# A change to a kernel

A Trainium2 kernel in raw Bass. Each change is traced through the code before it is run; then its result is given, and at the end why.

## The inputs

From the reference program:

~~~python
D_MODEL = 1024
BATCH = 1
SEQ = 512
DEPTH = 2
GRID_W = 64
CHUNK = 128
EPS = 1e-6
MIX_WIDTH = D_MODEL
RET_HEADS = 8
RET_DH = (MIX_WIDTH // 2) // RET_HEADS
RET_WIDTH = RET_HEADS * RET_DH
ROPE_BASE = 10000.0
NA_HEADS = 8
NA_DH = (MIX_WIDTH // 2) // NA_HEADS
NA_WIDTH = NA_HEADS * NA_DH
NA_WIN_R = 8
NA_WIN_C = 16
NA_QBLK = 16
AB_IN_DIM = 4 * RET_WIDTH + 3 * NA_WIDTH
SSD_INNER = 2 * D_MODEL
SSD_HEADDIM = 64
SSD_HEADS = SSD_INNER // SSD_HEADDIM
SSD_GROUPS = 4
SSD_HPG = SSD_HEADS // SSD_GROUPS
SSD_STATE = 128
SSD_CONV = 5
SSD_XBC = SSD_INNER + 2 * SSD_GROUPS * SSD_STATE
SSD_IN_DIM = SSD_INNER + SSD_XBC + 2 * SSD_HEADS
FFN_DIM = 2816
FFN_CONV = 3
N_EVEN = (DEPTH + 1) // 2
N_ODD = DEPTH // 2
CHUNK_2 = 64
N_MIXERS = 4
N_A = len(range(0, DEPTH, N_MIXERS))
N_B = len(range(1, DEPTH, N_MIXERS))
N_C = len(range(2, DEPTH, N_MIXERS))
N_D = len(range(3, DEPTH, N_MIXERS))
Q_BLOCK = 128
MLA_HEADS = 16
MLA_NOPE = 64
MLA_ROPE = 32
MLA_V = 64
def setup_inputs(seed=0):
    out = dict(first_inputs(seed))
    for name, value in second_inputs(seed + 1).items():
        if name != "x":
            out[name + "_2"] = value
    return out
def setup_inputs(seed=0):
    import zlib
    import numpy as np
    out = dict(_drawn_inputs(seed))
    spreads = {}
    factors = {'c_conv_b': 2.952,
     'norm_mix_2': 6.07,
     'norm_ffn_2': 3.682,
     'mla_q_norm_2': 8.0,
     'mla_kv_norm_2': 8.0,
     'mla_q_gain_2': 8.0,
     'mla_k_gain_2': 8.0,
     'mlstm_head_norm_2': 8.0}
    for name, (base, spread) in spreads.items():
        noise = np.random.default_rng([zlib.crc32(name.encode()), seed]).standard_normal(out[name].shape)
        drawn = base * np.exp(spread * noise) if base else spread * noise
        out[name] = __import__('jax').numpy.asarray(drawn.astype(out[name].dtype))
    for name, factor in factors.items():
        out[name] = (out[name] * factor).astype(out[name].dtype)
    return out
~~~

## The kernel

This version passes the check below. Parts that the changes do not touch are left out, as marked.

~~~python
import math
from contextlib import ExitStack
import numpy as np
import concourse.bass as bass
from concourse import mybir
F32 = mybir.dt.float32
F32R = mybir.dt.float32r
ALU = mybir.AluOpType
ACT = mybir.ActivationFunctionType
AX = mybir.AxisListType
P = 128
SEQ = 512
DM = 1024
KT = DM // P
NT = SEQ // P
EPS = 1e-6
HD = 64
BLOCK = 8 * P
RET_HEADS = 8
NA_HEADS = 8
GRID_W = 64
ROWS = SEQ // GRID_W
WIN_R, WIN_C, QBLK = 8, 16, 16
# ... lines 24 to 26 left out
MLA_HEADS, MLA_QK, MLA_NOPE, MLA_ROPE = 16, 96, 64, 32
# ... lines 28 to 37 left out
NEG = -1e30
# ... lines 39 to 42 left out
FIRST = {}
_at = 0
for _name, _n in STREAM:
    FIRST[_name] = _at
# ... lines 47 to 58 left out
TABLES = {"base": [("ident", P), ("ones", P)],
# ... lines 60 to 62 left out
TABLE_WORDS = {k: sum(n for _, n in v) for k, v in TABLES.items()}
RPB_READ = 48 * 15
# ... lines 65 to 97 left out
class At:
    def __init__(self, base, r=None, step=4):
        self.base, self.r, self.step = base, r, step
    def __add__(self, k):
        return At(self.base + k, self.r, self.step)
    def half(self):
        return At(self.base // 2, self.r, self.step // 2)
    def quarter(self):
        return At(self.base // 4, self.r, self.step // 4)
    def value(self, mult=1, plus=0):
        b = self.base * mult + plus
        return b if self.r is None else self.r * (self.step * mult) + b
def tiles(eng, lo, hi, group=4):
# ... lines 111 to 118 left out
def build(nc, A, stop=None):
    with ExitStack() as ctx:
        sems = {}
        def sem(name):
            if name not in sems:
                sems[name] = ctx.enter_context(nc.semaphore(name))
            return sems[name]
# ... lines 126 to 128 left out
        def place(name, n, dt=F32, at=None):
            if at is None:
                at = top[0]
                top[0] += (n + 7) // 8 * 8
            assert at + n <= words, (name, at, n, words)
            return nc.alloc_sbuf_tensor_at(name, [P, n], dt, offset=base_byte + 4 * at), at
        xT, _ = place("xT", KT * SEQ)
        wraw, w_at = place("wraw", 4 * BLOCK)
        wlo, _ = place("wlo", 4 * BLOCK, F32R, at=w_at)
        whi, _ = place("whi", 4 * BLOCK, F32R)
        hnhi, hn_at = place("hnhi", KT * SEQ, F32R)
        hnlo, _ = place("hnlo", KT * SEQ, F32R)
        ahi, a_at = place("ahi", 2 * SEQ, F32R)
        alo, _ = place("alo", 2 * SEQ, F32R)
        mT, m_at = place("mT", KT * SEQ)
# ... lines 144 to 150 stand in the diff
        over_hn, _ = place("over_hn", 2 * KT * SEQ, at=hn_at)
# ... lines 152 to 157 stand in the diff
        ident, ones = base_t[:, 0:P], base_t[:, P:2 * P]
        bank = [ctx.enter_context(nc.psum_tensor(f"bank{i}", [P, SEQ], F32)) for i in range(8)]
        def tile(m, lo=0, hi=P):
            if isinstance(m, At):
                if m.r is None:
# ... lines 163 to 166 left out
        def col(name, i=0, lo=0, hi=P):
            if isinstance(i, At):
                if i.r is not None:
                    return cols[lo:hi, bass.ds(i.value(1, COL[name]), 1)]
                i = i.base
            return cols[lo:hi, COL[name] + i:COL[name] + i + 1]
        def xt(m):
            return xT[:, m * SEQ:(m + 1) * SEQ]
        def mt(m):
            return mT[:, m * SEQ:(m + 1) * SEQ]
# ... lines 177 to 194 left out
        def ordered(name):
            steps = [0]
            def step(eng, instruction):
                steps[0] += 1
                instruction.then_inc(sem(name), 1)
                eng.wait_ge(sem(name), steps[0])
            return step
        act_order, dve_order = ordered("act_order"), ordered("dve_order")
        def extra(b):
            return 5 * PAIRS * sum(b >= FIRST[f"mlp_down{f}"] for f in range(2))
# ... lines 205 to 214 left out
                sp.wait_ge(sem("w_used"), i.value(1, -3))
# ... lines 216 to 230 left out
                    sp.wait_ge(sem("w_used"), i.value(1, -3))
# ... lines 232 to 240 left out
                    sp.wait_ge(sem("w_used"), i.value(1, extra(rest) - 3))
# ... lines 242 to 278 left out
        def act_split(act, i):
            if i.base >= NBLOCKS:
                return
            slot = i.base % 4
            act.wait_ge(sem(f"w_loaded{slot}"), i.quarter().value(16, 16))
            act.activation(whi[:, slot * BLOCK:(slot + 1) * BLOCK], wraw[:, slot * BLOCK:(slot + 1) * BLOCK],
                           ACT.Copy).then_inc(sem("w_hi"), 1)
        def act_split_quarter(act, i, q):
            at = i % 4 * BLOCK + q * 2 * P
            act.wait_ge(sem(f"w_loaded{i % 4}"), i // 4 * 16 + 16)
            ins = act.activation(whi[:, at:at + 2 * P], wraw[:, at:at + 2 * P], ACT.Copy)
            if q == 3:
                ins.then_inc(sem("w_hi"), 1)
        def dve_split_quarter(dve, i, q):
            at = i % 4 * BLOCK + q * 2 * P
            dve.wait_ge(sem("w_hi"), i + 1)
            ins = dve.tensor_tensor(wlo[:, at:at + 2 * P], wraw[:, at:at + 2 * P], whi[:, at:at + 2 * P], ALU.subtract)
            if q == 3:
                ins.then_inc(sem("w_lo"), 1)
        def dve_split(dve, i):
            if i.base >= NBLOCKS:
                return
            slot = i.base % 4
            dve.wait_ge(sem("w_hi"), i.value(1, 1 + extra(i.base)))
            dve.tensor_tensor(low_home(i), wraw[:, slot * BLOCK:(slot + 1) * BLOCK],
                              whi[:, slot * BLOCK:(slot + 1) * BLOCK], ALU.subtract).then_inc(sem("w_lo"), 1)
        def dve_split_half(dve, i, part):
            at = i.base % 4 * BLOCK + part * (BLOCK // 2)
            dve.wait_ge(sem("w_hi"), i.base + 1)
            ins = dve.tensor_tensor(wlo[:, at:at + BLOCK // 2], wraw[:, at:at + BLOCK // 2], whi[:, at:at + BLOCK // 2],
                                    ALU.subtract)
            if part:
                ins.then_inc(sem("w_lo"), 1)
        def low_home(i):
# ... lines 313 to 316 left out
            at = i.base % 4 * BLOCK
            return wlo[:, at:at + BLOCK]
        def w_parts(i, c, n=P):
            at = (i.base % 4) * BLOCK + c
            return whi[:, at:at + n], low_home(i)[:, c:c + n]
        def three(pe, out, w, a, start, stop):
            (wh, wl), (ah, al) = w, a
            pe.matmul(out, wh, ah, start=start, stop=False)
            pe.matmul(out, wh, al, start=False, stop=False)
            return pe.matmul(out, wl, ah, start=False, stop=stop)
        def hn_parts(k):
            return hnhi[:, k * SEQ:(k + 1) * SEQ], hnlo[:, k * SEQ:(k + 1) * SEQ]
        def act_exp_ln(act):
            act.preload_act_table_set("natural_log_exp_and_others")
        UP_OF = ["ab_in", "up0", "c_in", "up1", "mla_d", "mlp_up0", "ml_in", "mlp_up1"]
# ... lines 332 to 337 stand in the diff
        X_PIECES = (0, 2, 4)
        def act_norm(act, n):
            g, g0 = NORM_G[n]
            for m in range(KT):
                if n == 0:
                    if m == 0:
                        act.wait_ge(sem("moved0"), 32)
# ... lines 345 to 362 stand in the diff
                    act_split(act, At(FIRST[UP_OF[n]] + 2))
        def act_square(act, m):
# ... lines 365 to 371 stand in the diff
            for m in range(lo, hi):
                dve.wait_ge(sem("norm_sq"), 8 * n + m + 1)
                ins = dve.tensor_tensor(mt(0), mt(0), mt(m), ALU.add)
                if m < KT - 1:
                    dve_order(dve, ins)
                else:
                    ins.then_inc(sem("norm_added"), 1)
        def pe_norm_sum(pe, n):
            if n == 0:
                pe.wait_ge(sem("base_loaded"), 32)
            pe.wait_ge(sem("norm_added"), n + 1)
            pe.matmul(bank[4][:, :], ones, mt(0), start=True, stop=True).then_inc(sem("norm_sum"), 1)
# ... lines 384 to 422 left out
        def dve_scaled(dve, name, m, norm, out, done, scale=None, view=None, hi=P):
            wait_up(dve, name, m)
            if m.base == 0:
                dve.wait_ge(sem("norm_rstd"), norm + 1)
            src, by = bank[m.base % 4][0:hi, :], rstd[0:hi, :]
            if view:
                src, by = src.rearrange(view, r=ROWS), by.rearrange(view, r=ROWS)
            if scale is None:
                dve.tensor_tensor(out, src, by, ALU.mult).then_inc(sem(done), 1)
            else:
                dve.scalar_tensor_tensor(out=out, in0=src, scalar=scale, in1=by, op0=ALU.mult, op1=ALU.mult)\
                    .then_inc(sem(done), 1)
# ... lines 435 to 441 stand in the diff
            for lo, hi, read, more in segments:
                if more == TOKENS:
                    pe_tokens(pe, name, lo, read)
                    continue
                for m in tiles(pe, max(lo, first), hi):
                    i = m + b0
                    pe.wait_ge(sem("w_lo"), i.value(1, 1 + extra(b0)))
                    if read:
# ... lines 450 to 456 stand in the diff
                        between(pe, m.base)
        def pe_up_first(pe, b0, norm, lags):
            def weights(b):
                pe.wait_ge(sem("w_lo"), b0 + b + 1 + extra(b0))
            for s in range(KT + max(lags[-1], 1)):
                for b, lag in enumerate(lags):
                    if lag:
                        continue
                    if s < KT:
# ... lines 466 to 472 stand in the diff
                for b, lag in enumerate(lags):
                    k = s - max(lag, 1)
# ... lines 475 to 492 stand in the diff
                b = FIRST[name] + lo + i
                pe.wait_ge(sem("w_lo"), b + 1 + extra(FIRST[name]))
                for t in range(NT):
# ... lines 496 to 503 left out
                mm.then_inc(sem("w_used"), 1)
# ... lines 505 to 520 left out
        def wait_up(eng, name, m):
            eng.wait_ge(sem("w_used"), m.value(1, FIRST[name] + 1 + extra(FIRST[name])))
        def act_high(act, name, k):
            src, ready, _ = MIXERS[name]
            ready(act, k)
            if k.base >= 2:
                act.wait_ge(sem("w_used"), k.value(1, FIRST[name] - 1 + extra(FIRST[name])))
            c = (k.base % 2) * SEQ
            act.activation(ahi[:, c:c + SEQ], src(k), ACT.Copy).then_inc(sem("a_hi"), 1)
        def dve_low_part(dve, name, k):
            dve.wait_ge(sem("a_hi"), k.value(1, A0[name] + 1))
            c = (k.base % 2) * SEQ
            dve.tensor_tensor(alo[:, c:c + SEQ], MIXERS[name][0](k), ahi[:, c:c + SEQ], ALU.subtract).then_inc(sem("a_lo"), 1)
        def split_at(name, K, k):
            return k.r is not None or {"c_out": 2, "ml_out": 1}.get(name, 0) <= k.base < K - 1
        def act_down(act, name, K, begun):
            b0 = FIRST[name]
# ... lines 538 to 543 left out
        def dve_down(dve, name, K, begun):
            b0 = FIRST[name]
            for lo, hi in ((0, 4), (4, K - 2), (K - 2, K)):
                for k in tiles(dve, lo, hi):
# ... lines 548 to 551 left out
                    if split_at(name, K, k):
                        dve_split(dve, k + (b0 + 2))
                    if name == "ml_out" and k.r is None and k.base in (1, 3):
                        dve_ml_gate(dve, 2 + k.base // 3)
        def pe_down(pe, name, K, d, free):
            b0 = FIRST[name]
            order = BANKS_FREED.get(name, (4, 5, 6, 7, 0, 1, 2, 3))
            def part(k, m):
# ... lines 560 to 566 stand in the diff
                    pe.wait_ge(sem("w_lo"), k.value(1, b0 + 1 + extra(b0)))
                    for m in order if lo == 0 else range(KT):
                        if lo == 0:
# ... lines 570 to 590 stand in the diff
                    pe_ssd_total(pe, 3)
                if name == "ml_out" and (k, lo) == (1, 0):
                    pe_ml_total(pe, 3)
                pe_row(pe, name, k, lo, hi)
        def pe_row(pe, name, k, lo, hi):
            if lo == 0:
                pe.wait_ge(sem("a_lo"), A0[name] + k + 1)
                pe.wait_ge(sem("w_lo"), FIRST[name] + k + 1 + extra(FIRST[name]))
            for m in BANKS_FREED[name][lo:hi]:
                if k == 0:
                    MIXERS[name][2](pe, m)
                mm = pe_product(pe, name, At(k), m)
            if hi == KT:
                mm.then_inc(sem("w_used"), 1)
        def pe_product(pe, name, k, m):
            c = (k.base % 2) * SEQ
            return three(pe, bank[m][:, :], w_parts(k + FIRST[name], m * P), (ahi[:, c:c + SEQ], alo[:, c:c + SEQ]),
# ... lines 608 to 685 stand in the diff
                    wait_down(dve, name, K, d, m)
                    dve.tensor_tensor(xt(m), xt(m), bank[m][:, :], ALU.add).then_inc(sem("x_ready"), 1)
                if m >= 1 and d < 7:
                    dve_low(dve, d + 1, m - 1)
                if m == 3:
                    dve_split(dve, At(FIRST[name] + K + 1))
        D_OF = {"ab_out": (0, 8), "down0": (1, 22), "c_out": (2, 16), "down1": (3, 22),
                "mla_o": (4, 8), "mlp_down0": (5, 32), "ml_out": (6, 8), "mlp_down1": (7, 32)}
        A0 = {}
        taken = 0
        for name_, (_, k_) in D_OF.items():
# ... lines 697 to 704 left out
        def act_ffn_up(act, f):
            b0 = FIRST[f"up{f}"]
            for lo, hi in ((0, 4), (4, 40), (40, 44)):
                for m in tiles(act, lo, hi):
# ... lines 709 to 714 left out
                    if m.base >= 4:
                        act.wait_ge(sem("ffn_hidden"), m.half().value(1, 22 * f - 1))
                    act.activation(cbuf(m), ubuf(m), ACT.Identity, bias=col("fb", m + 44 * f),
                                   scale=col("fw", m + (132 * f + 44))).then_inc(sem("ffn_center"), 1)
# ... lines 719 to 721 left out
        def dve_ffn_up(dve, f):
            b0 = FIRST[f"up{f}"]
            for lo, hi in ((0, 4), (4, 40), (40, 44)):
                for m in tiles(dve, lo, hi):
# ... lines 726 to 738 left out
                    dve.scalar_tensor_tensor(out=c[:, 1:SEQ], in0=u[:, 0:SEQ - 1], scalar=col("fw", m + 132 * f),
                                             in1=c[:, 1:SEQ], op0=ALU.mult, op1=ALU.add).then_inc(sem("ffn_left"), 1)
# ... lines 741 to 778 left out
        def summed(f, what, n=None):
# ... lines 780 to 787 left out
        HALF_N = SEQ // 2
# ... lines 789 to 818 left out
                sp.wait_ge(sem("w_lo"), i - 3 + extra(i))
# ... lines 820 to 822 left out
                sp.wait_ge(sem("w_lo"), max(split(f, q, n) for q in ("a11", "a12", "a22")))
# ... lines 824 to 831 left out
            pool.wait_ge(sem("w_used"), used(f, "a11", PAIRS - 1))
# ... lines 833 to 847 left out
            def high(q, n):
                if n == 0 or (q, n) == ("a22", 1):
                    act.wait_ge(sem("w_used"), plain_used(f, {"a11": 4, "s1": 4, "a12": 5, "s2": 5, "s3": 2, "s4": 2, "a22": 3}[q]))
                else:
                    act.wait_ge(sem("w_used"), used(f, q, n - 2 if q == "a22" else n - 1))
                if q in SUM_AT:
                    act.wait_ge(sem("sum_dve"), summed(f, q, n))
                    src = sum_raw(q)
                else:
                    wait_block(act, f, n, q == "a22")
                    src = block_raw(f, n, q)
                act.activation(quarter_hi(f, q, n), src, ACT.Copy).then_inc(sem("w_hi"), 1)
            def copy_z(n):
                act.wait_ge(sem("w_used"), used(f, "a11", n))
# ... lines 862 to 870 left out
                act.wait_ge(sem("w_used"), used(f, "s4", n))
                act.activation(pair_tile(n, 0, 1), pair_bank(n, "w"), ACT.Relu).then_inc(sem("mlp_relu"), 1)
            def relu_x(n):
                act.wait_ge(sem("w_used"), used(f, "a12", n))
                act.activation(pair_tile(n, 0, 0), pair_bank(n, "x"), ACT.Relu)
            def relu_z(n):
                act.wait_ge(sem("w_used"), used(f, "a22", n))
                act.activation(pair_tile(n, 1, 0), pair_bank(n, "z"), ACT.Relu).then_inc(sem("mlp_relu"), 1)
            def copy_w(n):
                act.wait_ge(sem("w_used"), used(f, "s1", n))
# ... lines 881 to 934 left out
            act.wait_ge(sem("w_lo"), split(f, "s4", PAIRS - 1))
            act_high(act, f"mlp_down{f}", At(0))
            act_high(act, f"mlp_down{f}", At(1))
            act.wait_ge(sem("w_used"), used(f, "s2", PAIRS - 1))
# ... lines 939 to 944 left out
            act.wait_ge(sem("w_used"), used(f, "a22", PAIRS - 1))
# ... lines 946 to 977 left out
                    dve.wait_ge(sem("w_lo"), split(f, q, n - 1))
# ... lines 979 to 983 left out
            def low(q, n):
                dve.wait_ge(sem("w_hi"), split(f, q, n))
                src = sum_raw(q) if q in SUM_AT else block_raw(f, n, q)
                dve.tensor_tensor(quarter_low(q, n), src, quarter_hi(f, q, n), ALU.subtract).then_inc(sem("w_lo"), 1)
            def sum_w(n):
                dve.wait_ge(sem("w_used"), used(f, "s2", n))
# ... lines 990 to 992 left out
                dve.wait_ge(sem("w_used"), used(f, "s3", n))
# ... lines 994 to 1054 left out
                pe.wait_ge(sem("w_lo"), split(f, q, n))
# ... lines 1056 to 1072 left out
                mm.then_inc(sem("w_used"), 1)
# ... lines 1074 to 1140 left out
        def pe_softmax(pe, n0, items, soft, turned, turn_banks, first, before, hook, begun, part=None, turn_ahead=False):
# ... lines 1142 to 1198 left out
                                       scale=items[n]["scale"][e], accum_out=stat(1, n, e)).then_inc(sem("item_exp"), 1)
                hook(act, n)
        def dve_softmax(dve, n0, items, soft, ready, hook, part=None):
# ... lines 1202 to 1342 left out
        def rows(h):
            return (h % 2) * HD, (h % 2) * HD + HD
# ... lines 1345 to 1385 left out
            dve.wait_ge(sem("base_loaded"), 32)
# ... lines 1387 to 1401 left out
                act.wait_ge(sem("w_used"), FIRST["ab_in"] + 28)
# ... lines 1403 to 1509 left out
            pool.wait_ge(sem("w_used"), FIRST["ab_in"] + 28)
# ... lines 1511 to 1528 left out
            def between(pe, m):
                if m == 4:
                    pe_columns(pe, 0, bank[5])
# ... lines 1532 to 1551 left out
            def ready(dve, n):
                dve.wait_ge(sem("na_table"), 6 * (n // 4) + 6)
                if n == 1:
                    dve.wait_ge(sem("ret_valued"), 15)
# ... lines 1556 to 1631 left out
            def between(pe, m):
                pe_dt(pe, {6: 0, 8: 1, 12: 2}.get(m))
                if m >= 21:
                    pe_turn(pe, 0, m - 21)
# ... lines 1636 to 1704 left out
            dve.wait_ge(sem("w_used"), Z0 + j + 1)
# ... lines 1706 to 1787 left out
            def added(j):
                pool.wait_ge(sem("group_sq"), j + 1)
                if j % 4 >= 2:
                    pool.wait_ge(sem("squares_added"), j // 4 * 3 + j % 4 - 1)
                if j % 4:
                    pool.tensor_tensor(ssd_squares(1), ssd_squares(1), ssd_squares(0), ALU.add).then_inc(sem("squares_added"), 1)
# ... lines 1794 to 1846 left out
                    pe.wait_ge(sem("w_lo"), Z0 + j + 1)
# ... lines 1848 to 1852 left out
                    mm.then_inc(sem("w_used"), 1)
# ... lines 1854 to 1880 left out
            def square(j):
                act.wait_ge(sem("ssd_gated"), j + 1)
                if j % 4 == 1:
                    act.wait_ge(sem("group_sum"), j // 4)
                elif j:
                    act.wait_ge(sem("squares_added"), j // 4 * 3 + max(j % 4 - 1, 0))
                act.activation(ssd_squares(j), tile(XC + j), ACT.Square).then_inc(sem("group_sq"), 1)
# ... lines 1888 to 2017 left out
        RMS = [(0, 3, "qn", Q_RANK), (3, 5, "kvn", KV_RANK)]
# ... lines 2019 to 2070 left out
                dve.wait_ge(sem("w_used"), FIRST["mla_d"] + 6)
# ... lines 2072 to 2096 left out
            def between(pe, m):
                if m == 3:
                    pe_latent_sums(pe, 0)
# ... lines 2100 to 2112 left out
                eng.wait_ge(sem("w_used"), PROJ[i][0] + 1)
# ... lines 2114 to 2128 left out
                pe.wait_ge(sem("w_lo"), b + 1)
# ... lines 2130 to 2142 left out
                mm.then_inc(sem("w_used" if LAST[i] else "proj_done"), 1)
# ... lines 2144 to 2280 left out
        MLA_ITEMS = [mla_item(n) for n in range(32)]
# ... lines 2282 to 2371 left out
                                   scale=MLA_ITEMS[m]["scale"][e], accum_out=mla_stat(1, m, e)).then_inc(sem("item_exp"), 1)
# ... lines 2373 to 2477 left out
            def between(pe, m):
                pe_ml_gates(pe, {5: 0, 6: 1, 8: 2}.get(m))
                if m == 4:
                    pe_columns(pe, 6, bank[7][:, 256:260])
# ... lines 2482 to 2610 left out
                    pe.wait_ge(sem("w_lo"), i + 1 + extra(i))
# ... lines 2612 to 2615 left out
                    mm.then_inc(sem("w_used"), 1)
# ... lines 2617 to 2657 left out
            def root(h):
                act.wait_ge(sem("group_sum"), h + 1 + 4)
                act_rsqrt(act, ml_bank(h, 2)[:, :], ml_r(h), 1.0 / 256, EPS, "group_rstd")
# ... lines 2661 to 2762 left out
        def ml_ready(eng, k):
            eng.wait_ge(sem("ml_out"), k.value(1, 1))
# ... lines 2765 to 2777 left out
        def hidden(kind, base):
            def ready(eng, k):
                eng.wait_ge(sem(kind), k.value(1, base + 1))
# ... lines 2781 to 2791 left out
        MIXERS = {"ab_out": (ab_src, ab_ready, ab_free), "c_out": (ssd_src, ssd_ready, ssd_free),
# ... lines 2793 to 2799 left out
        POST = {0: ("mix_post", 0), 1: ("ffn_post", 0), 2: ("mix_post", 8), 3: ("ffn_post", 8)}
# ... lines 2801 to 2805 left out
            return 2
        def act_out(act, name):
            d, K = D_OF[name]
# ... lines 2809 to 2821 stand in the diff
            d, K = D_OF[name]
            pe_down(pe, name, K, d, MIXERS[name][2])
        block = ctx.enter_context(nc.Block())
        @block.sync
        def _(sp):
# ... lines 2827 to 2834 left out
            load_x(2)
            sp.dma_start(base_t[:, :], A["t_base"]).then_inc(sem("base_loaded"), 16)
# ... lines 2837 to 2843 stand in the diff
        def _(pool):
            for v, c in CONSTS.items():
# ... lines 2846 to 2848 left out
            pool.dma_start(arena[:, AB_T["blk64"]:AB_T["blk64"] + TABLE_WORDS["ab"]], A["t_ab"])\
                .then_inc(sem("tables_loaded"), 16)
# ... lines 2851 to 2864 stand in the diff
            pool_pairs(pool, 0)
            pool.wait_ge(sem("w_used"), used(0, "a22", PAIRS - 1))
            pool.dma_start(arena[:, ML_T["stepF"]:ML_T["stepF"] + TABLE_WORDS["step"]], A["t_step"])\
# ... lines 2868 to 2871 left out
        def _(act):
            act.dma_start(cols[:, 0:KT], A["cols"][:, 0:KT]).then_inc(sem("moved0"), 16)
            act_exp_ln(act)
            act.wait_ge(sem("consts"), 3)
# ... lines 2876 to 2881 stand in the diff
            act_exp_ln(act)
            act_out(act, "down0")
# ... lines 2884 to 2900 left out
        def _(dve):
# ... lines 2902 to 3029 left out
    rows = [rpb.reshape(NA_HEADS, -1)[:, s:s + RPB_READ] for s in (15 * (15 - c) + 7 - r for c in range(QBLK) for r in range(ROWS))]
# ... lines 3031 to 3046 left out
~~~

## The check

Each version is built for the chip and then run in the instruction-level simulator with its race detector on. The run must end, and the outputs must be finite and agree with the reference within bounds. A version can fail by a data race, a semaphore race, a deadlock, NaN or inf, wrong values, a read of memory that it has not written, or a refusal by the build. The simulator fills memory that was never written with NaN and refuses most reads of bytes that still belong to an earlier tile.

## Change 1, to the kernel above

~~~diff
--- before.py
+++ after.py
@@ -144,7 +144,7 @@
         rstd, _ = place("rstd", SEQ)
         sq, sq_at = place("sq", 2 * SEQ)
         cols, _ = place("cols", NCOLS)
-        base_t, _ = place("base_t", TABLE_WORDS["base"])
+        base_t, base_at = place("base_t", TABLE_WORDS["base"])
         stats, _ = place("stats", 32)
         arena_n = words - top[0]
         arena, arena_at = place("arena", arena_n)
@@ -152,6 +152,7 @@
         cq_parts, _ = place("cq_parts", 6 * SEQ, F32R, at=m_at)
         over_a, _ = place("over_a", 4 * SEQ, at=a_at)
         quarter_lo, _ = place("quarter_lo", 7 * QUARTER, F32R, at=arena_at + MLP_TILES * SEQ + 4 * 2 * QUARTER)
+        round_ones, _ = place("round_ones", P, F32R, at=base_at + P)
         odd_lo, _ = place("odd_lo", QUARTER, F32R, at=sq_at + QUARTER)
         tok_hi, _ = place("tok_hi", 4 * 2 * QUARTER, F32R, at=arena_at + MLP_TILES * SEQ)
         tok_lo, _ = place("tok_lo", 4 * 2 * QUARTER, F32R, at=m_at)
@@ -332,6 +333,7 @@
         NORM_G = [("mix_pre", 0), ("ffn_pre", 0), ("mix_pre", 8), ("ffn_pre", 8),
                   ("mix2", 0), ("ffn2", 0), ("mix2", 8), ("ffn2", 8)]
         POSTED = (1, 2, 3, 4)
+        ROWS_BEFORE = (0, 8, 24, 40, 56, 72, 80, 88)
         def act_rsqrt(act, src, dst, scale, eps, done, lo=0, hi=P, power=-0.5):
             act_order(act, act.activation(dst, src, ACT.Ln, bias=const(eps, lo, hi), scale=scale))
             act.activation(dst, dst, ACT.Exp, scale=power).then_inc(sem(done), 1)
@@ -345,18 +347,8 @@
                     elif m in X_PIECES:
                         act.wait_ge(sem(f"moved{X_PIECES.index(m)}"), 16)
                 else:
-                    if n in POSTED and m == 0:
-                        act.wait_ge(sem("post_unit"), 10 * n - 8)
-                        act.activation(hn_parts(0)[0][:, 0:HALF], xt(0)[:, 0:HALF], ACT.Copy, scale=col(g, g0))
-                    act.wait_ge(sem("x_ready"), 8 * (n - 1) + m + 1)
-                if n in POSTED and m == 0:
-                    act.activation(hn_parts(0)[0][:, HALF:SEQ], xt(0)[:, HALF:SEQ], ACT.Copy, scale=col(g, g0))\
-                        .then_inc(sem("norm_hi"), 1)
-                    act_square(act, 0)
-                    continue
+                    act.wait_ge(sem("x_ready"), 8 * (n - 5) + m + 1)
                 act.activation(hn_parts(m)[0], xt(m), ACT.Copy, scale=col(g, g0 + m)).then_inc(sem("norm_hi"), 1)
-                if n in POSTED:
-                    act_square(act, m)
                 if n == 0 and m == 1 or n > 4 and m == 2:
                     act_split(act, At(FIRST[UP_OF[n]] + 1))
                 if m == 5 and n > 4:
@@ -365,7 +357,7 @@
             act.activation(mt(m), xt(m), ACT.Square).then_inc(sem("norm_sq"), 1)
         def dve_low(dve, n, m):
             g, g0 = NORM_G[n]
-            dve.wait_ge(sem("norm_hi"), 8 * n + m + 1)
+            dve.wait_ge(sem("norm_hi"), ROWS_BEFORE[n] + m + 1)
             dve.scalar_tensor_tensor(out=hn_parts(m)[1], in0=xt(m), scalar=col(g, g0 + m), in1=hn_parts(m)[0],
                                      op0=ALU.mult, op1=ALU.subtract).then_inc(sem("hn_ready"), 1)
         def dve_norm_sum(dve, n, lo, hi):
@@ -435,7 +427,10 @@
         def pe_up(pe, name, norm, segments, between=None):
             b0 = FIRST[name]
             first = 3 if norm in POSTED else 2
-            pe_up_first(pe, b0, norm, (0, 0, 1) if norm in POSTED else (0, 3) if norm else (0, 2))
+            if norm in POSTED:
+                pe_up_halves(pe, b0, norm)
+            else:
+                pe_up_first(pe, b0, norm, (0, 3) if norm else (0, 2))
             if between:
                 for m in range(first):
                     between(pe, m)
@@ -450,7 +445,7 @@
                         pe.wait_ge(sem(read), m.value(1, more))
                     for k in range(KT):
                         mm = three(pe, bank[m.base % 4][:, :], w_parts(i, k * P), hn_parts(k), k == 0, k == KT - 1)
-                        if m.r is None and m.base == first and k == (1 if norm in POSTED else 3):
+                        if m.r is None and m.base == first and k == (4 if norm in POSTED else 3):
                             pe_norm_sum(pe, norm)
                     mm.then_inc(sem("w_used"), 1)
                     if between and m.r is None:
@@ -466,7 +461,7 @@
                         if s == 0:
                             weights(b)
                         if b == 0:
-                            pe.wait_ge(sem("norm_hi"), 8 * norm + s + 1)
+                            pe.wait_ge(sem("norm_hi"), ROWS_BEFORE[norm] + s + 1)
                         (wh, wl), high = w_parts(At(b0 + b), s * P), hn_parts(s)[0]
                         pe.matmul(bank[b][:, :], wh, high, start=s == 0, stop=False)
                         pe.matmul(bank[b][:, :], wl, high, start=False, stop=False)
@@ -475,18 +470,55 @@
                     if not 0 <= k < KT:
                         continue
                     if b == 0:
-                        pe.wait_ge(sem("hn_ready"), 8 * norm + k + 1)
+                        pe.wait_ge(sem("hn_ready"), ROWS_BEFORE[norm] + k + 1)
                     if lag:
                         if k == 0:
                             weights(b)
-                            if norm in POSTED:
-                                pe.wait_ge(sem("post_unit"), 10 * norm - 7 + b)
                         mm = three(pe, bank[b][:, :], w_parts(At(b0 + b), k * P), hn_parts(k), k == 0, k == KT - 1)
                     else:
                         mm = pe.matmul(bank[b][:, :], w_parts(At(b0 + b), k * P)[0], hn_parts(k)[1], start=False,
                                        stop=k == KT - 1)
                     if k == KT - 1:
                         mm.then_inc(sem("w_used"), 1)
+        LAG = 4
+        def pe_up_halves(pe, b0, norm):
+            d = norm - 1
+            def term(b, k, c, w, a, stop=False):
+                return pe.matmul(bank[b][:, c:c + HALF], w_parts(At(b0 + b), k * P)[w], hn_parts(k)[a][:, c:c + HALF],
+                                 start=k == 0 and w == 0 and a == 0, stop=stop)
+            def begin(b, i):
+                if i == 0:
+                    pe.wait_ge(sem("w_lo"), b0 + b + 1 + extra(b0))
+                pe.wait_ge(sem("post_unit"), 16 * d + 8 * i + b + 1)
+                pe.wait_ge(sem("post_sq"), squared(d, "raw", b))
+            for i, c in enumerate(HALVES):
+                for s in range(KT + LAG):
+                    if s < KT:
+                        pe.wait_ge(sem("norm_hi"), ROWS_BEFORE[norm] + 8 * i + s + 1)
+                        for b in range(2):
+                            if s == 0:
+                                begin(b, i)
+                            term(b, s, c, 0, 0)
+                            term(b, s, c, 1, 0)
+                    k = s - 1
+                    if 0 <= k < KT:
+                        pe.wait_ge(sem("hn_ready"), ROWS_BEFORE[norm] + 8 * i + k + 1)
+                        for b in range(2):
+                            mm = term(b, k, c, 0, 1, k == KT - 1)
+                            if i and k == KT - 1:
+                                mm.then_inc(sem("w_used"), 1)
+                    k = s - LAG
+                    if k >= 0:
+                        if k == 0:
+                            begin(2, i)
+                        if i == 0 and k == SUM_AT_ROW:
+                            pe_post_sum(pe, d, 1)
+                        term(2, k, c, 0, 0)
+                        term(2, k, c, 0, 1)
+                        mm = term(2, k, c, 1, 0, k == KT - 1)
+                if i:
+                    mm.then_inc(sem("w_used"), 1)
+        SUM_AT_ROW = 5
         TOKENS = "tokens"
         def pe_tokens(pe, name, lo, read):
             for i in range(4):
@@ -560,7 +592,7 @@
                 return pe_product(pe, name, k, m)
             if name in FIRST_ROWS:
                 pe_down_first(pe, name)
-            last = K - 1 if d < 4 else K - 2
+            last = K - 2
             for lo, hi in ((2, last),) if name in FIRST_ROWS else ((0, 1), (1, last)):
                 for k in tiles(pe, lo, hi):
                     pe.wait_ge(sem("a_lo"), k.value(1, A0[name] + 1))
@@ -570,21 +602,51 @@
                             free(pe, m)
                         mm = part(k, m)
                     mm.then_inc(sem("w_used"), 1)
-            skew = K - 1 - last
-            for s in range(KT + 2 * skew):
-                if s in (0, 2 * skew):
+            if d < 4:
+                pe_down_halves(pe, name, K, d)
+                return
+            for s in range(KT + 2):
+                if s in (0, 2):
                     k = last + (s > 0)
                     pe.wait_ge(sem("a_lo"), A0[name] + k + 1)
                     pe.wait_ge(sem("w_lo"), b0 + k + 1 + extra(b0))
-                if skew and s < KT:
+                if s < KT:
                     mm = part(At(K - 2), s)
                     if s == KT - 1:
                         mm.then_inc(sem("w_used"), 1)
-                if s >= 2 * skew:
-                    m = s - 2 * skew
+                if s >= 2:
+                    m = s - 2
                     part(At(K - 1), m).then_inc(sem("down_done" if m < KT - 1 else "w_used"), 1)
-            if d < 4:
-                pe_post(pe, d)
+        def pe_down_halves(pe, name, K, d):
+            b0 = FIRST[name]
+            def ready(k):
+                pe.wait_ge(sem("a_lo"), A0[name] + k + 1)
+                pe.wait_ge(sem("w_lo"), b0 + k + 1 + extra(b0))
+            def half(k, m, c, stop=False):
+                a = k % 2 * SEQ + c
+                out, (wh, wl) = bank[m][:, c:c + HALF], w_parts(At(b0 + k), m * P)
+                pe.matmul(out, wh, ahi[:, a:a + HALF], start=False, stop=False, skip_group_check=bool(c))
+                pe.matmul(out, wh, alo[:, a:a + HALF], start=False, stop=False, skip_group_check=bool(c))
+                return pe.matmul(out, wl, ahi[:, a:a + HALF], start=False, stop=stop, skip_group_check=bool(c))
+            ready(K - 2)
+            for m in range(KT):
+                if m < 4:
+                    pe_product(pe, name, At(K - 2), m)
+                else:
+                    half(K - 2, m, 0)
+            ready(K - 1)
+            for m in range(KT):
+                half(K - 1, m, 0, True).then_inc(sem("down_done"), 1)
+            for m in range(4, KT):
+                pe.wait_ge(sem("post_sq"), squared(d, 0, m))
+                mm = half(K - 2, m, HALF)
+            mm.then_inc(sem("w_used"), 1)
+            for m in range(KT):
+                if m == 0:
+                    pe.wait_ge(sem("post_added"), added(d, "scaled"))
+                if m == 3:
+                    pe_post_sum(pe, d, 0)
+                half(K - 1, m, HALF, True).then_inc(sem("down_done" if m < KT - 1 else "w_used"), 1)
         def pe_down_first(pe, name):
             for k, lo, hi in FIRST_ROWS[name]:
                 if name == "c_out" and (k, lo) == (1, 2):
@@ -608,78 +670,167 @@
                          k.r is None and k.base == 0, k.r is None and k.base == D_OF[name][1] - 1)
         def wait_down(eng, name, K, d, m):
             if m < KT - 1:
-                eng.wait_ge(sem("down_done"), 7 * d + m + 1)
+                eng.wait_ge(sem("down_done"), 60 + 7 * (d - 4) + m + 1)
             else:
                 eng.wait_ge(sem("w_used"), FIRST[name] + K + extra(FIRST[name]))
         HALF = SEQ // 2
         HALVES = (0, HALF)
-        def post_squares(c):
-            return bank[c // HALF][:, c:c + HALF]
-        def post_sq(m):
-            return over_hn[:, m * SEQ:(m + 1) * SEQ]
+        SUM_BANKS = (0, 3)
+        def post_sum(i):
+            return bank[SUM_BANKS[i]][:, 0:HALF]
+        def post_sq(m, c):
+            return over_hn[:, m * SEQ + c:m * SEQ + c + HALF]
+        def post_parts(c):
+            return hn_parts(7)[1][:, c:c + HALF], hn_parts(6)[1][:, c:c + HALF]
+        X_BY_DVE = (0, 1, 4)
+        def x_added(d, i, m):
+            if m in X_BY_DVE:
+                return sem("x_dve"), len(X_BY_DVE) * (2 * d + i) + X_BY_DVE.index(m) + 1
+            return sem("x_pool"), (KT - len(X_BY_DVE)) * (2 * d + i) + m - sum(j < m for j in X_BY_DVE) + 1
+        def wait_half(eng, name, K, d, i, m):
+            if i and m == KT - 1:
+                eng.wait_ge(sem("w_used"), FIRST[name] + K + extra(FIRST[name]))
+            else:
+                eng.wait_ge(sem("down_done"), 15 * d + 8 * i + m + 1)
+        SQUARES = ([(0, m) for m in range(KT)] + [(1, 0), ("raw", 0), (0, "sum"), (1, 1), ("raw", 1), (1, 2), ("raw", 2)]
+                   + [(1, m) for m in range(3, KT)] + [(1, "sum")])
+        def squared(d, i, m):
+            return len(SQUARES) * d + SQUARES.index((i, m)) + 1
+        ADDED = {"scaled": 1, ("sum", 0): 2, ("low", 0): 3, ("sum", 1): 4, ("low", 1): 5}
+        def added(d, what):
+            return len(ADDED) * d + ADDED[what]
+        def post_gain(d, m):
+            return POST[d][0], POST[d][1] + m
         def act_post(act, name, K, d):
-            act_split(act, At(FIRST[name] + K + 1))
+            g, g0 = NORM_G[d + 1]
+            nxt = FIRST[name] + K
+            def square(i, m):
+                c = HALVES[i]
+                wait_half(act, name, K, d, i, m)
+                act.activation(post_sq(m, c), bank[m][:, c:c + HALF], ACT.Square).then_inc(sem("post_sq"), 1)
+            def raw(m):
+                act.activation(mt(m)[:, HALF:SEQ], bank[m][:, HALF:SEQ], ACT.Copy, scale=col(*post_gain(d, m)))\
+                    .then_inc(sem("post_sq"), 1)
+            def sum_high(i):
+                act.wait_ge(sem("post_added"), added(d, ("sum", i)))
+                act.activation(post_parts(HALVES[i])[0], post_sq(0, HALVES[i]), ACT.Copy).then_inc(sem("post_sq"), 1)
+            def root(i):
+                act.wait_ge(sem("post_sum"), 2 * d + i + 1)
+                act_rsqrt(act, post_sum(i), rstd[:, HALVES[i]:HALVES[i] + HALF], 1.0 / DM, EPS, "post_rstd")
+            def high(i, m):
+                c = HALVES[i]
+                act.wait_ge(*x_added(d, i, m))
+                act.activation(hn_parts(m)[0][:, c:c + HALF], xt(m)[:, c:c + HALF], ACT.Copy, scale=col(g, g0 + m))\
+                    .then_inc(sem("norm_hi"), 1)
+            act_split(act, At(nxt + 1))
             for m in range(KT):
-                wait_down(act, name, K, d, m)
-                act.activation(post_sq(m), bank[m][:, :], ACT.Square).then_inc(sem("post_sq"), 1)
-            act_split(act, At(FIRST[name] + K + 2))
-            for c in HALVES:
-                act.wait_ge(sem("post_sum"), 2 * d + (1 if c == 0 else 2))
-                act_rsqrt(act, post_squares(c), rstd[:, c:c + HALF], 1.0 / DM, EPS, "post_rstd")
-        def pe_post(pe, d):
-            for c in HALVES:
-                pe.wait_ge(sem("post_scaled"), 2 * d + (2 if c else 1))
-                for m in (KT - 2, 0, KT - 1):
-                    if m == 0:
-                        pe.wait_ge(sem("post_added"), d + 1)
-                    else:
-                        pe.wait_ge(sem("post_sq"), 8 * d + m + 1)
-                    mm = pe.matmul(post_squares(c), ones, post_sq(m)[:, c:c + HALF], start=m == KT - 2, stop=m == KT - 1)
-                mm.then_inc(sem("post_sum"), 1)
-            pe.wait_ge(sem("post_rstd"), 2 * d + 1)
-            pe_busy(pe, bank[0], 5)
-        def pe_busy(pe, out, n):
-            for _ in range(n):
-                pe.matmul(out[:, 0:2 * P], ones, base_t[:, 0:2 * P], start=True, stop=True)
-        def dve_post(dve, name, K, d, g, g0):
-            dve_split(dve, At(FIRST[name] + K + 1))
-            dve.wait_ge(sem("post_sq"), 8 * d + 1)
-            dve.tensor_scalar(mt(0), bank[0][:, :], col(g, g0), None, ALU.mult).then_inc(sem("post_scaled"), 1)
-            dve.wait_ge(sem("post_scaled"), 2 * d + 1)
-            for m in range(1, KT - 2):
-                dve.wait_ge(sem("post_sq"), 8 * d + m + 1)
-                ins = dve.tensor_tensor(post_sq(0), post_sq(0), post_sq(m), ALU.add)
-                if m < KT - 3:
+                square(0, m)
+            square(1, 0)
+            raw(0)
+            sum_high(0)
+            square(1, 1)
+            raw(1)
+            square(1, 2)
+            raw(2)
+            root(0)
+            for m in range(3, KT):
+                square(1, m)
+                if m == 5:
+                    high(0, 0)
+                if m == 6:
+                    high(0, 1)
+            act_split(act, At(nxt + 2))
+            for m in range(2, KT):
+                high(0, m)
+            sum_high(1)
+            root(1)
+            for m in range(KT):
+                high(1, m)
+                act_square(act, m)
+        def pe_post_sum(pe, d, i):
+            pe.wait_ge(sem("post_added"), added(d, ("low", i)))
+            if i:
+                pe.wait_ge(sem("post_unit"), 16 * d + SUM_BANKS[1] + 1)
+            else:
+                pe.wait_ge(sem("post_sq"), squared(d, "raw", 0))
+            high, low = post_parts(HALVES[i])
+            pe.matmul(post_sum(i), round_ones[:, :], high, start=True, stop=False)
+            pe.matmul(post_sum(i), round_ones[:, :], low, start=False, stop=True).then_inc(sem("post_sum"), 1)
+        def dve_post(dve, name, K, d):
+            n = d + 1
+            g, g0 = POST[d]
+            ng, ng0 = NORM_G[n]
+            def add(i, m):
+                c = HALVES[i]
+                dve.wait_ge(sem("post_sq"), squared(d, i, m))
+                ins = dve.tensor_tensor(post_sq(0, c), post_sq(0, c), post_sq(m, c), ALU.add)
+                if m < KT - 1:
                     dve_order(dve, ins)
                 else:
                     ins.then_inc(sem("post_added"), 1)
-            dve.tensor_scalar(mt(1), bank[1][:, :], col(g, g0 + 1), None, ALU.mult).then_inc(sem("post_scaled"), 1)
-            dve_split_half(dve, At(FIRST[name] + K + 2), 0)
+            def sum_low(i):
+                high, low = post_parts(HALVES[i])
+                dve.wait_ge(sem("post_sq"), squared(d, i, "sum"))
+                dve.tensor_tensor(low, post_sq(0, HALVES[i]), high, ALU.subtract).then_inc(sem("post_added"), 1)
+            def unit(i, m):
+                c = HALVES[i]
+                y, by = mt(m)[:, c:c + HALF], rstd[:, c:c + HALF]
+                if m == 0:
+                    dve.wait_ge(sem("post_rstd"), 2 * d + i + 1)
+                if i == 0:
+                    dve.wait_ge(sem("post_sq"), squared(d, "raw" if m < 3 else 1, m))
+                if m == 0 and i == 0:
+                    dve.wait_ge(sem("post_added"), added(d, "scaled"))
+                if m == 0 or i and m < 3:
+                    dve.tensor_tensor(y, y, by, ALU.mult).then_inc(sem("post_unit"), 1)
+                else:
+                    dve.scalar_tensor_tensor(out=y, in0=bank[m][:, c:c + HALF], scalar=col(g, g0 + m), in1=by,
+                                             op0=ALU.mult, op1=ALU.mult).then_inc(sem("post_unit"), 1)
+            def x_add(i, m):
+                c = HALVES[i]
+                dve.wait_ge(sem("post_unit"), 16 * d + 8 * i + m + 1)
+                dve.tensor_tensor(xt(m)[:, c:c + HALF], xt(m)[:, c:c + HALF], mt(m)[:, c:c + HALF], ALU.add)\
+                    .then_inc(x_added(d, i, m)[0], 1)
+            def low(i, m):
+                c = HALVES[i]
+                dve.wait_ge(sem("norm_hi"), ROWS_BEFORE[n] + 8 * i + m + 1)
+                dve.scalar_tensor_tensor(out=hn_parts(m)[1][:, c:c + HALF], in0=xt(m)[:, c:c + HALF], scalar=col(ng, ng0 + m),
+                                         in1=hn_parts(m)[0][:, c:c + HALF], op0=ALU.mult, op1=ALU.subtract)\
+                    .then_inc(sem("hn_ready"), 1)
+            def rows(i, lag, after):
+                for m in range(KT + lag):
+                    if m < KT:
+                        unit(i, m)
+                        if m in X_BY_DVE:
+                            x_add(i, m)
+                    if m >= lag:
+                        low(i, m - lag)
+                    after(m)
+            def between(m):
+                if m == 3:
+                    dve_split(dve, At(FIRST[name] + K + 2))
+                if m >= 7:
+                    add(1, m - 4)
+            dve_split(dve, At(FIRST[name] + K + 1))
+            dve.wait_ge(sem("post_sq"), squared(d, 0, 0))
+            dve.tensor_scalar(mt(0)[:, 0:HALF], bank[0][:, 0:HALF], col(g, g0), None, ALU.mult).then_inc(sem("post_added"), 1)
+            for m in range(1, KT):
+                add(0, m)
+            sum_low(0)
+            add(1, 1)
+            add(1, 2)
+            rows(0, 2, between)
+            add(1, 6)
+            add(1, 7)
+            sum_low(1)
+            rows(1, 2, lambda m: None)
+        def pool_post(pool, d):
             for i, c in enumerate(HALVES):
-                dve.wait_ge(sem("post_rstd"), 2 * d + i + 1)
-                y, x = mt(0)[:, c:c + HALF], xt(0)[:, c:c + HALF]
-                dve.tensor_tensor(y, y, rstd[:, c:c + HALF], ALU.mult).then_inc(sem("post_unit"), 1)
-                dve.wait_ge(sem("post_unit"), 10 * d + 2 * i + 1)
-                dve.tensor_tensor(x, x, y, ALU.add).then_inc(sem("x_ready" if i else "post_unit"), 1)
-                if i == 0:
-                    dve_split_half(dve, At(FIRST[name] + K + 2), 1)
-            dve.wait_ge(sem("post_scaled"), 2 * d + 2)
-            dve.tensor_tensor(mt(1), mt(1), rstd[:, :], ALU.mult).then_inc(sem("post_unit"), 1)
-            dve.wait_ge(sem("post_unit"), 10 * d + 4)
-            dve.tensor_tensor(xt(1), xt(1), mt(1), ALU.add).then_inc(sem("x_ready"), 1)
-            for m in range(2, KT + 2):
-                if m == 3:
-                    dve.wait_ge(sem("post_unit"), 10 * d + 5)
-                    dve.tensor_tensor(xt(2), xt(2), mt(2), ALU.add).then_inc(sem("x_ready"), 1)
-                if m < KT:
-                    dve.scalar_tensor_tensor(out=mt(m), in0=bank[m][:, :], scalar=col(g, g0 + m), in1=rstd[:, :],
-                                             op0=ALU.mult, op1=ALU.mult).then_inc(sem("post_unit"), 1)
-                dve_low(dve, d + 1, m - 2)
-        def pool_post(pool, d):
-            pool.wait_ge(sem("x_ready"), 8 * d + 3)
-            for m in range(3, KT):
-                pool.wait_ge(sem("post_unit"), 10 * d + m + 3)
-                pool.tensor_tensor(xt(m), xt(m), mt(m), ALU.add).then_inc(sem("x_ready"), 1)
+                for m in range(KT):
+                    if m not in X_BY_DVE:
+                        pool.wait_ge(sem("post_unit"), 16 * d + 8 * i + m + 1)
+                        pool.tensor_tensor(xt(m)[:, c:c + HALF], xt(m)[:, c:c + HALF], mt(m)[:, c:c + HALF], ALU.add)\
+                            .then_inc(x_added(d, i, m)[0], 1)
         def dve_add(dve, name, K, d):
             for m in range(KT + 1):
                 if m < KT:
@@ -2809,13 +2960,13 @@
             act_down(act, name, K, begun(name))
             if d < 4:
                 act_post(act, name, K, d)
-            if d < 7:
+            elif d < 7:
                 act_norm(act, d + 1)
         def dve_out(dve, name):
             d, K = D_OF[name]
             dve_down(dve, name, K, begun(name))
             if d < 4:
-                dve_post(dve, name, K, d, *POST[d])
+                dve_post(dve, name, K, d)
             else:
                 dve_add(dve, name, K, d)
         def pe_out(pe, name):
@@ -2837,7 +2988,7 @@
             sp.dma_start(cols[:, KT:NCOLS], A["cols"][:, KT:NCOLS]).then_inc(sem("base_loaded"), 16)
             sp_stream(sp)
             for m in range(KT):
-                sp.wait_ge(sem("x_ready"), 56 + m + 1)
+                sp.wait_ge(sem("x_ready"), 24 + m + 1)
                 sp.dma_start(A["out"][m * P:(m + 1) * P, :], xt(m)).then_inc(sem("out_stored"), 16)
             sp.wait_ge(sem("out_stored"), 16 * KT)
         @block.gpsimd
@@ -2851,14 +3002,12 @@
             pool.dma_start(arena[:, NA_BIAS:NA_BIAS + NA_HEADS * RPB_READ], A["rpb"]).then_inc(sem("side_loaded"), 16)
             pool_na_tables(pool)
             pool_post(pool, 0)
-            pool.wait_ge(sem("x_ready"), 8)
             pool.dma_start(arena[:, SSD_T["stepF"]:SSD_T["stepF"] + TABLE_WORDS["step"]], A["t_step"])\
                 .then_inc(sem("tables_loaded"), 16)
             pool_post(pool, 1)
             pool_decays(pool)
             pool_post(pool, 2)
             pool_post(pool, 3)
-            pool.wait_ge(sem("x_ready"), 24)
             pool.dma_start(arena[:, MLA_T["mmask"]:MLA_T["mmask"] + TABLE_WORDS["mla"]], A["t_mla"])\
                 .then_inc(sem("tables_loaded"), 16)
             pool_mla(pool)
@@ -2876,6 +3025,8 @@
             act_split(act, At(0))
             act_norm(act, 0)
             act_ab_up(act)
+            act.wait_ge(sem("base_loaded"), 32)
+            act.activation(round_ones[:, :], ones, ACT.Copy)
             act_ab(act)
             act_out(act, "ab_out")
             act_ffn_up(act, 0)
~~~

### Trace

1. Hunks in order.
- `base_at` is kept. The new F32R tensor `round_ones` aliases the words of `ones` in `base_t`.
- `ROWS_BEFORE` rebases `norm_hi` and `hn_ready`. `act_norm` loses its POSTED branch, and `x_ready` is rebased to `8*(n-5)`.
- `pe_up` calls `pe_up_halves` (banks 0-2, column halves, `post_unit`, `post_sq`). `pe_norm_sum` moves to k=4.
- `pe_down` calls `pe_down_halves` for d<4 (banks 0-7). The `down_done` base becomes 60.
- `act_post`, `dve_post` and `pool_post` are rewritten per half. Sums go to banks 0 and 3. New semaphores are `x_dve` and `x_pool`. `pe_busy` and `post_scaled` are removed.
- The store waits become 24+m+1. Two Pool `x_ready` waits are removed.
- ScalarE gains `act.activation(round_ones[:, :], ones, ACT.Copy)`.

2. Counts.
- `norm_hi`: norm 0 gives 8, norms 1-4 give 16 each, norms 5-7 give 8 each. The running totals are 0, 8, 24, 40, 56, 72, 80, 88, which matches `ROWS_BEFORE`.
- `down_done`: 8+7 = 15 per d<4, so 60 after four.
- `x_ready` now comes only from `dve_add`, d=4..7. Norm 5 waits for 1..8 and the store for 25..32, both consistent.
- `SQUARES` has 8+7+5+1 = 21 entries. The ScalarE order in `act_post` produces the increments in that order.
- `post_added` arrives as scaled, sum0, low0, sum1, low1, which matches `ADDED`.
- `w_used`: two per down tail, three per up start, as before.

3. Deadlock in the down tail?
- PE `half(K-2, 4..7, HALF)` needs squares (0,4..7), which need `down_done` 5..8, already issued.
- `pe_post_sum(d,0)` at m=3 needs raw0 and low0. Raw0 follows square(1,0), which needs `down_done` 9, issued at m=0. Low0 needs `sum_high(0)`, which needs the adds of half 0. All precede it.
- ScalarE `high(0,0)` follows square(1,5) and needs `x_dve` 1, so `unit(0,0)`, so `root(0)`, issued earlier.
- DVE `dve_split(K+2)` comes after unit(0,3) and low(0,1). ScalarE issues `act_split(nxt+2)` after high(0,1) and square(1,7). That split's load waits on lines left out.
- `unit(0,7)` needs square (1,7), which needs `w_used` from the PE tail. No cycle appears here.

4. Deadlock in `pe_up_halves`? With i=0, s runs 0..11. At s=9, k=5, and `pe_post_sum(d,1)` needs low1. DVE reaches low1 after `rows(0)`, adds (1,3..7) and ScalarE `sum_high(1)`. None of these needs PE past s=9. With i=1, `begin` needs `post_unit` 9..11, hence `root(1)`, hence that sum, already issued. The chain closes.

5. PSUM banks between PE and readers. The Trainium skill, "PSUM — Partial Sum Buffer", states that two engines on one bank and quadrant collide even on disjoint columns.
- ScalarE square(0,m) follows `down_done` m+1. The PE's next write to bank m is:
  - For m≥4, guarded by `squared(d,0,m)`.
  - For m=0, guarded by "scaled", which itself follows square(0,0).
  - For m=1..3, after the wait `squared(d,0,7)` from the preceding loop.
- DVE `unit(0,m)` waits for "raw" m or (1,m), the last ScalarE read of that bank, which follows the PE's final write.
- Bank 0 sum: raw0 and "scaled" are done before it, `root(0)` reads after `post_sum`, and `begin(0,0)` waits `post_unit` 1, which follows `post_rstd`.
- Bank 3 sum in columns 0:256 waits `post_unit` 4. `unit(1,3)` reads columns 256:512 after `post_rstd` 2d+2, so after `root(1)`.
- Bank 4 `pe_norm_sum` waits `norm_added`, after `dve_post`. These are ordered.

6. Written bits.
- The half-1 group has `start=True` at k=0. It clears the bits of the whole bank and leaves the finished half-0 data in place. Half 1 then accumulates on its own columns.
- In `pe_down_halves` no start occurs until bank 0 is complete.
- `skip_group_check` covers the matmuls after a stop. Values hold.

7. Aliases in `over_hn`.
- `post_sq(m,c)` shares bytes with `hn_parts(m)[0]`.
- `high(0,m)` follows low0 through `post_sum` and `post_rstd`. `high(0,0)` overwrites `post_sq(0,0)` only after `sum_low(0)`.
- `post_parts(c)` sits in `hnlo` rows 7 and 6. `low(0,6)` follows `post_rstd`, so the PE has finished reading them. Half 1 works the same way.
- `raw(m)` writes `mt(m)` half 1 after `down_done`. `unit(1,m<3)` reads it after later `post_sq` waits.
- `act_square(m)` overwrites all of `mt(m)` after `x_added(1,m)`. Half 0 was awaited at `high(0,m)`.
- `sum_high` and `sum_low` carry their waits. No race is found.

8. Removed Pool waits. The `t_step` DMA previously followed `x_ready` 8, that is, completion of Pool's own last add. Now it follows only the wait `post_unit` 16d+16. That wait still implies that all down matmuls and mixer reads of step d are finished. The DMA writes `arena`, while the adds touch `xT` and `mT`. The second removed wait (24) was already weaker than `pool_post(3)`'s waits. Both removals are safe.

9. The new `round_ones` write.
- It writes words `base_at+P .. base_at+2P`, the bytes of `ones`.
- Earlier reader: `pe_norm_sum(0)` reads `ones` inside `ab_in`. `act_ab_up` is left out. It presumably holds the root of that sum, which would order the two, but the lines do not show it.
- The write carries no `then_inc` of its own. The first read under the name `round_ones` is in `pe_post_sum(0,0)`, after `post_sq` waits on later ScalarE instructions such as raw0. The same skill page calls the ScalarE queue strict FIFO and says engine-attached increments fire on completion. Many such increments lie between the write and this read.

10. Do other readers of those bytes remain?
- `pe_norm_sum` still reads `ones` through `base_t` for norms 1..7, after the bytes were rewritten under the name `round_ones`. The value remains 1.0.
- The passing code also reads bytes under a second name: `wlo` over `wraw`, and `over_hn`. There, however, each name is rewritten before it is read again. Here `base_t` is never rewritten. The check refuses bytes of an earlier tile, a notion tied to tile slots. Whether it applies to these hand-placed tensors, the Trainium skill does not say.
- Any PE use of `ones` in the retention and neighbourhood phase, right after `act_ab_up`, could overlap the write. `pe_columns` and `pe_softmax` are left out.
- The write sits after `act_ab_up`, whose PE waits are unseen. The PE phase after it waits on ScalarE exponentials. No printed line shows an unordered reader.

11. Operand legality. Both matmul operands in `pe_post_sum` are F32R written by ScalarE or DVE. Each DVE instruction has at most one PSUM input. Pool touches SBUF only. The two new semaphores are offset by one removed. `HALF` and `SUM_AT_ROW` are bound before the engine bodies run.

12. Weighing. Counts, waits, banks and aliases close on the printed lines. The riskiest new access is the in-place `round_ones` write. Its reader is ordered by `pe.wait_ge(sem("post_sq"), squared(d, "raw", 0))`, while its order against unseen PE reads of `ones` is open. That leaves a race as the first possible failure and a refused stale read as the second. Neither is shown, so the forecast is a pass with moderate confidence.

Verdict before the run: it passes the check (chance of passing: 57 in 100).

### Result

The version read memory that it had not written, or went out of bounds.

~~~text
RuntimeError: Attempt to read data for sbuf tensor base_t_61 (id: 18) accessed memory that's potentially conflicting with
  - round_ones_68 (line 134, 
~~~

## Trying a fix

Step 10 names it: a read through `base_t` (the message's `base_t_61`, id 18) meets bytes since rewritten as `round_ones_68`, allocated at line 134, where the message is cut. A repair needs bytes outside `base_t`; free `hnlo` row 5 spares the arena.

~~~diff
--- before.py
+++ after.py
@@ -145,5 +145,5 @@
         sq, sq_at = place("sq", 2 * SEQ)
         cols, _ = place("cols", NCOLS)
-        base_t, base_at = place("base_t", TABLE_WORDS["base"])
+        base_t, _ = place("base_t", TABLE_WORDS["base"])
         stats, _ = place("stats", 32)
         arena_n = words - top[0]
@@ -153,5 +153,4 @@
         over_a, _ = place("over_a", 4 * SEQ, at=a_at)
         quarter_lo, _ = place("quarter_lo", 7 * QUARTER, F32R, at=arena_at + MLP_TILES * SEQ + 4 * 2 * QUARTER)
-        round_ones, _ = place("round_ones", P, F32R, at=base_at + P)
         odd_lo, _ = place("odd_lo", QUARTER, F32R, at=sq_at + QUARTER)
         tok_hi, _ = place("tok_hi", 4 * 2 * QUARTER, F32R, at=arena_at + MLP_TILES * SEQ)
@@ -683,4 +682,6 @@
         def post_parts(c):
             return hn_parts(7)[1][:, c:c + HALF], hn_parts(6)[1][:, c:c + HALF]
+        def round_ones():
+            return hn_parts(5)[1][:, HALF:HALF + P]
         X_BY_DVE = (0, 1, 4)
         def x_added(d, i, m):
@@ -714,4 +715,6 @@
             def sum_high(i):
                 act.wait_ge(sem("post_added"), added(d, ("sum", i)))
+                if i == 0:
+                    act.activation(round_ones(), ones, ACT.Copy)
                 act.activation(post_parts(HALVES[i])[0], post_sq(0, HALVES[i]), ACT.Copy).then_inc(sem("post_sq"), 1)
             def root(i):
@@ -755,6 +758,6 @@
                 pe.wait_ge(sem("post_sq"), squared(d, "raw", 0))
             high, low = post_parts(HALVES[i])
-            pe.matmul(post_sum(i), round_ones[:, :], high, start=True, stop=False)
-            pe.matmul(post_sum(i), round_ones[:, :], low, start=False, stop=True).then_inc(sem("post_sum"), 1)
+            pe.matmul(post_sum(i), round_ones(), high, start=True, stop=False)
+            pe.matmul(post_sum(i), round_ones(), low, start=False, stop=True).then_inc(sem("post_sum"), 1)
         def dve_post(dve, name, K, d):
             n = d + 1
@@ -3027,5 +3030,4 @@
             act_ab_up(act)
             act.wait_ge(sem("base_loaded"), 32)
-            act.activation(round_ones[:, :], ones, ACT.Copy)
             act_ab(act)
             act_out(act, "ab_out")
~~~

`base_t` is never rewritten, so its reads stay valid. The copy precedes `sum_high(0)`'s increment, which reaches PE through `sum_low`. Half 0 leaves columns 256:384 of row 5 alone; `low(1, 5)` overwrites them only after both sums, through `post_rstd`. No count or space total changes. The risks are an unseen user of that row during the tail and a second fault that the refusal hid, so passing is likely but not certain. Chance of passing: 73 in 100.

The patched version passed the check.

The run confirms that `base_t` can be read again once nothing is written over `ones`; the patched version was not run on a chip. The patch cures the fault by removing the overlap and adds no wait. It gives up the single early copy: `sum_high(0)` now refills `round_ones()` in each of four tails. That left-out lines leave `hnlo` row 5 free was a guess, which the pass supports. The try's "needs bytes outside `base_t`" is too strong: by the pattern of `wraw` and `wlo`, rewriting the bytes under each name before it is read again should also do, though that was not run.

## Why change 1 failed

The deciding rule comes from the message: most reads through one tensor of bytes last written through an overlapping tensor are refused by the simulator, hand-placed tensors included. The instruction is not named; the likely reader is `pe_norm_sum` for norm 1, or an earlier one in lines left out. Before the change no printed line placed a tensor over `base_t`. On a chip the copy would likely write back the constant already there, so only the checker objects (not run).

The trace in hindsight. Step 10 reached the spot and left it open. It called the refusal "a notion tied to tile slots". That was assumed without checking, and the message shows it false for `alloc_sbuf_tensor_at` tensors.

The printed code pointed the other way. The step itself observed that the other aliases are rewritten under a name before being read under it, and `ones` was the exception.

Step 12 said "Neither is shown", yet the write and the later `pe_norm_sum` read are both printed, and norm 1 follows the write on every schedule. Its "Counts, waits, banks and aliases close on the printed lines" is false for the aliases, and the forecast of a pass was wrong. It ranked a merely possible race with unseen readers above this. The patched version cannot have that race, since it no longer writes over `ones`. The counts of step 2 (88, 60, 21) recount correctly.

To carry over. When a change makes two tensors overlap, with `at=` for instance, list every read of the shared bytes through one name that follows a write through the other, and check that a write under the name being read comes between. An unchanged value does not satisfy the simulator.
